# Expert phase of the MoE layer: side work moved from a queue to fixed steps, result write-back cut into stages, weight lookahead by split pieces, engine order kept as written

A Trainium2 kernel in Tile, reviewed for correctness before it was run.

## The reference

~~~python
import math
import jax, jax.numpy as jnp
from jax import lax
import numpy as np
D_MODEL = 1024
BATCH = 1
SEQ = 256
DEPTH = 2
GRID_W = 64
CTX_LEN = 256
CHUNK = 32
EPS = 1e-6
LB_FLOOR = 1e-30
MIX_WIDTH = D_MODEL
GLA_HEADS = 4
GLA_WIDTH = MIX_WIDTH // 2
GLA_DV = GLA_WIDTH // GLA_HEADS
GLA_DK = GLA_DV // 2
GLA_QK = GLA_HEADS * GLA_DK
GLA_GATE_RANK = 16
GLA_GATE_NORM = 16.0
HGRN_HEADS = 4
HGRN_WIDTH = MIX_WIDTH - GLA_WIDTH
HGRN_DV = HGRN_WIDTH // HGRN_HEADS
HGRN_DK = 128
HGRN_QK = HGRN_HEADS * HGRN_DK
IN_SPLITS = (GLA_QK, GLA_QK, GLA_WIDTH, GLA_WIDTH, GLA_GATE_RANK, GLA_GATE_RANK,
             HGRN_QK, HGRN_QK, HGRN_QK, HGRN_WIDTH, HGRN_WIDTH)
IN_WIDTH = sum(IN_SPLITS)
D_FF = 256 * math.ceil(8 * D_MODEL / 3 / 256)
N_EXPERTS = 8
TOP_K = 2
D_EXPERT = 7 * D_MODEL // 2
N_DENSE = (DEPTH + 1) // 2
N_MOE = DEPTH // 2
kernel_name = "hybrid_gla_hgrn2_moe_diffusion_block"
def rmsnorm(x, g):
    xf = x.astype(jnp.float32)
    y = xf * lax.rsqrt(jnp.mean(xf * xf, axis=-1, keepdims=True) + EPS)
    return (y * g.astype(jnp.float32)).astype(x.dtype)
def ada_rmsnorm(x, g, shift, scale):
    return rmsnorm(x, g) * (1 + scale) + shift
def to_heads(t, n_heads):
    b, l, _ = t.shape
    return t.reshape(b, l, n_heads, -1).transpose(0, 2, 1, 3)
def merge_heads(t):
    b, h, l, d = t.shape
    return t.transpose(0, 2, 1, 3).reshape(b, l, h * d)
def to_colmajor(t, rows):
    b, l, ch = t.shape
    return t.reshape(b, rows, GRID_W, ch).transpose(0, 2, 1, 3).reshape(b, l, ch)
def from_colmajor(t, rows):
    b, l, ch = t.shape
    return t.reshape(b, GRID_W, rows, ch).transpose(0, 2, 1, 3).reshape(b, l, ch)
def chunk_gla(q, k, v, log_f, s0):
    b_, h_, l_, _ = q.shape
    dv = v.shape[-1]
    n = l_ // CHUNK
    def blocks(t):
        return jnp.moveaxis(t.astype(jnp.float32).reshape(b_, h_, n, CHUNK, t.shape[-1]), 2, 0)
    lower_tri = jnp.tril(jnp.ones((CHUNK, CHUNK), dtype=bool))[:, :, None]
    def step(state, blk):
        qc, kc, vc, gc = blk
        b = jnp.cumsum(gc, axis=2)
        b_last = b[:, :, -1, :]
        o_inter = jnp.einsum('bhcd,bhde->bhce', qc * jnp.exp(b), state)
        diff = b[:, :, :, None, :] - b[:, :, None, :, :]
        decay = jnp.where(lower_tri, jnp.exp(jnp.where(lower_tri, diff, 0.0)), 0.0)
        scores = jnp.einsum('bhid,bhjd,bhijd->bhij', qc, kc, decay)
        o = o_inter + jnp.einsum('bhij,bhje->bhie', scores, vc)
        k_dec = kc * jnp.exp(b_last[:, :, None, :] - b)
        new_state = state * jnp.exp(b_last)[..., None] + jnp.einsum('bhcd,bhce->bhde', k_dec, vc)
        return new_state, o
    final, o = lax.scan(step, s0, (blocks(q), blocks(k), blocks(v), blocks(log_f)))
    o = jnp.moveaxis(o, 0, 2).reshape(b_, h_, l_, dv)
    return o, final
def bidir_recurrence(ctx_in, lat_in, n_heads, need_ctx):
    qc, kfc, kbc, vc, gfc, gbc = [to_heads(t, n_heads) for t in ctx_in]
    ql, kfl, kbl, vl, gfl, gbl = [to_heads(t, n_heads) for t in lat_in]
    flip = lambda t: jnp.flip(t, axis=2)
    b_, h_, _, dk = qc.shape
    s0 = jnp.zeros((b_, h_, dk, vc.shape[-1]), jnp.float32)
    o_cf, s_cf = chunk_gla(qc, kfc, vc, gfc, s0)
    o_cb, s_cb = chunk_gla(flip(qc), flip(kbc), flip(vc), flip(gbc), s0)
    o_lf, _ = chunk_gla(ql, kfl, vl, gfl, s_cf)
    o_lb, _ = chunk_gla(flip(ql), flip(kbl), flip(vl), flip(gbl), s_cb)
    o_lat = o_lf + flip(o_lb)
    o_ctx = (o_cf + flip(o_cb)) if need_ctx else None
    return o_ctx, o_lat
def hgrn_forget(f_pre, lb):
    f_pre = f_pre.astype(jnp.float32)
    log_lb = jnp.log(jnp.maximum(lb, LB_FLOOR))
    log_f = jnp.logaddexp(log_lb, jnp.log1p(-lb) + jax.nn.log_sigmoid(f_pre))
    k = (1.0 - lb) * jax.nn.sigmoid(-f_pre)
    return k, log_f
def project(h, w_in, gate_w2, gate_b, lb):
    p = h @ w_in
    offsets = np.cumsum(np.array(IN_SPLITS))[:-1].tolist()
    gq, gk, gv, gg, grf, grb, hq, hff, hfb, hv, hg = jnp.split(p, offsets, axis=-1)
    gla_q = gq * (GLA_DK ** -0.5)
    gla_lf = jax.nn.log_sigmoid((grf @ gate_w2[0] + gate_b[0]).astype(jnp.float32)) / GLA_GATE_NORM
    gla_lb = jax.nn.log_sigmoid((grb @ gate_w2[1] + gate_b[1]).astype(jnp.float32)) / GLA_GATE_NORM
    hq = jax.nn.silu(hq)
    hk_f, hlf_f = hgrn_forget(hff, lb[0])
    hk_b, hlf_b = hgrn_forget(hfb, lb[1])
    gla = (gla_q, gk, gk, gv, gla_lf, gla_lb)
    hgrn = (hq, hk_f, hk_b, hv, hlf_f, hlf_b)
    return gla, gg, hgrn, hg
def head_out(o, norm_g, dtype):
    return merge_heads(rmsnorm(o, norm_g).astype(dtype))
def token_mix(h_ctx, h_lat, w_in, gate_w2, gate_b, gla_g, hgrn_g, lb, w_out, need_ctx):
    rows = h_lat.shape[1] // GRID_W
    gla_c, gate_gla_c, hgrn_c, gate_hgrn_c = project(h_ctx, w_in, gate_w2, gate_b, lb)
    gla_l, gate_gla_l, hgrn_l, gate_hgrn_l = project(h_lat, w_in, gate_w2, gate_b, lb)
    o_gla_c, o_gla_l = bidir_recurrence(gla_c, gla_l, GLA_HEADS, need_ctx)
    hgrn_l_cm = tuple(to_colmajor(t, rows) for t in hgrn_l)
    o_hg_c, o_hg_l = bidir_recurrence(hgrn_c, hgrn_l_cm, HGRN_HEADS, need_ctx)
    dt = h_lat.dtype
    mix_l = jnp.concatenate([
        head_out(o_gla_l, gla_g, dt) * jax.nn.silu(gate_gla_l),
        from_colmajor(head_out(o_hg_l, hgrn_g, dt), rows) * jax.nn.silu(gate_hgrn_l)], axis=-1)
    y_lat = mix_l @ w_out
    y_ctx = None
    if need_ctx:
        mix_c = jnp.concatenate([
            head_out(o_gla_c, gla_g, dt) * jax.nn.silu(gate_gla_c),
            head_out(o_hg_c, hgrn_g, dt) * jax.nn.silu(gate_hgrn_c)], axis=-1)
        y_ctx = mix_c @ w_out
    return y_ctx, y_lat
def swiglu(h, w1, w3, w2):
    return (jax.nn.silu(h @ w1) * (h @ w3)) @ w2
def moe_swiglu(h, router, w1, w3, w2):
    b, l, d = h.shape
    t = h.reshape(b * l, d)
    logits = (t @ router).astype(jnp.float32)
    top_v, top_i = lax.top_k(logits, TOP_K)
    top_w = jax.nn.softmax(top_v, axis=-1)
    gates = jnp.sum(jax.nn.one_hot(top_i, N_EXPERTS, dtype=jnp.float32) * top_w[..., None], axis=1)
    gates = gates.astype(t.dtype)
    y = jnp.zeros_like(t)
    for e in range(N_EXPERTS):
        y = y + gates[:, e:e + 1] * swiglu(t, w1[e], w3[e], w2[e])
    return y.reshape(b, l, d)
def channel_mix(h, layer, ffn_w1, ffn_w3, ffn_w2, moe_router, moe_w1, moe_w3, moe_w2):
    i = layer // 2
    if layer % 2 == 0:
        return swiglu(h, ffn_w1[i], ffn_w3[i], ffn_w2[i])
    return moe_swiglu(h, moe_router[i], moe_w1[i], moe_w3[i], moe_w2[i])
def setup_inputs(seed: int = 0) -> dict:
    key = jax.random.key(seed)
    ks = jax.random.split(key, 24)
    nrm = lambda k, shape, s: jax.random.normal(k, shape, jnp.float32) * s
    D = D_MODEL
    return {
        "x": nrm(ks[0], (BATCH, SEQ, D), 1.0),
        "c": nrm(ks[1], (BATCH, D), 1.0),
        "ctx": nrm(ks[2], (BATCH, CTX_LEN, D), 1.0),
        "c_ctx": nrm(ks[3], (D,), 1.0),
        "w_mod": nrm(ks[4], (DEPTH, D, 6 * D), 0.5 * D ** -0.5),
        "b_mod": nrm(ks[5], (DEPTH, 6 * D), 0.01),
        "norm1_g": 1.0 + nrm(ks[6], (DEPTH, D), 0.05),
        "norm2_g": 1.0 + nrm(ks[7], (DEPTH, D), 0.05),
        "w_in": nrm(ks[8], (DEPTH, D, IN_WIDTH), D ** -0.5),
        "gla_gate_w2": nrm(ks[9], (DEPTH, 2, GLA_GATE_RANK, GLA_QK), GLA_GATE_RANK ** -0.5),
        "gla_gate_b": nrm(ks[10], (DEPTH, 2, GLA_QK), 0.1),
        "gla_norm_g": 1.0 + nrm(ks[11], (DEPTH, GLA_DV), 0.05),
        "hgrn_norm_g": 1.0 + nrm(ks[12], (DEPTH, HGRN_DV), 0.05),
        "hgrn_lb": 1.0 + nrm(ks[13], (DEPTH, 2, HGRN_QK), 0.1),
        "w_out": nrm(ks[14], (DEPTH, MIX_WIDTH, D), MIX_WIDTH ** -0.5),
        "ffn_w1": nrm(ks[15], (N_DENSE, D, D_FF), D ** -0.5),
        "ffn_w3": nrm(ks[16], (N_DENSE, D, D_FF), D ** -0.5),
        "ffn_w2": nrm(ks[17], (N_DENSE, D_FF, D), D_FF ** -0.5),
        "moe_router": nrm(ks[18], (N_MOE, D, N_EXPERTS), D ** -0.5),
        "moe_w1": nrm(ks[19], (N_MOE, N_EXPERTS, D, D_EXPERT), D ** -0.5),
        "moe_w3": nrm(ks[20], (N_MOE, N_EXPERTS, D, D_EXPERT), D ** -0.5),
        "moe_w2": nrm(ks[21], (N_MOE, N_EXPERTS, D_EXPERT, D), D_EXPERT ** -0.5),
        "final_norm_g": 1.0 + nrm(ks[22], (D,), 0.05),
    }
def reference(x, c, ctx, c_ctx, w_mod, b_mod, norm1_g, norm2_g, w_in, gla_gate_w2, gla_gate_b,
              gla_norm_g, hgrn_norm_g, hgrn_lb, w_out, ffn_w1, ffn_w3, ffn_w2, moe_router,
              moe_w1, moe_w3, moe_w2, final_norm_g):
    lb_soft = jax.nn.softmax(hgrn_lb.astype(jnp.float32), axis=0)
    lb_all = jnp.maximum(jnp.cumsum(lb_soft, axis=0) - lb_soft[0], 0.0)
    silu_c = jax.nn.silu(c)
    silu_cc = jax.nn.silu(c_ctx)
    for l in range(DEPTH):
        last = l == DEPTH - 1
        m_lat = jnp.split((silu_c @ w_mod[l] + b_mod[l])[:, None, :], 6, axis=-1)
        m_ctx = jnp.split(silu_cc @ w_mod[l] + b_mod[l], 6, axis=-1)
        h_lat = ada_rmsnorm(x, norm1_g[l], m_lat[0], m_lat[1])
        h_ctx = ada_rmsnorm(ctx, norm1_g[l], m_ctx[0], m_ctx[1])
        y_ctx, y_lat = token_mix(h_ctx, h_lat, w_in[l], gla_gate_w2[l], gla_gate_b[l],
                                 gla_norm_g[l], hgrn_norm_g[l], lb_all[l], w_out[l], not last)
        x = x + m_lat[2] * y_lat
        h_lat = ada_rmsnorm(x, norm2_g[l], m_lat[3], m_lat[4])
        x = x + m_lat[5] * channel_mix(h_lat, l, ffn_w1, ffn_w3, ffn_w2,
                                       moe_router, moe_w1, moe_w3, moe_w2)
        if not last:
            ctx = ctx + m_ctx[2] * y_ctx
            h_ctx = ada_rmsnorm(ctx, norm2_g[l], m_ctx[3], m_ctx[4])
            ctx = ctx + m_ctx[5] * channel_mix(h_ctx, l, ffn_w1, ffn_w3, ffn_w2,
                                               moe_router, moe_w1, moe_w3, moe_w2)
    return rmsnorm(x, final_norm_g)
_drawn_inputs = setup_inputs
def setup_inputs(seed=0):
    import zlib
    import numpy as np
    out = dict(_drawn_inputs(seed))
    spreads = {}
    factors = {'gla_gate_b': 5.952, 'gla_norm_g': 3.845, 'hgrn_norm_g': 4.35, 'hgrn_lb': 8.0}
    for name, (base, spread) in spreads.items():
        noise = np.random.default_rng([zlib.crc32(name.encode()), seed]).standard_normal(out[name].shape)
        drawn = base * np.exp(spread * noise) if base else spread * noise
        out[name] = __import__('jax').numpy.asarray(drawn.astype(out[name].dtype))
    for name, factor in factors.items():
        out[name] = (out[name] * factor).astype(out[name].dtype)
    return out
~~~

## The kernel before

This version passed the check below.

Parts that the change does not touch are left out, as marked.

~~~python
from contextlib import ExitStack
import concourse.bass as bass
from concourse import mybir
from concourse.bass import ds
F32 = mybir.dt.float32
F32R = mybir.dt.float32r
BF16 = mybir.dt.bfloat16
I32 = mybir.dt.int32
U8 = mybir.dt.uint8
AF = mybir.ActivationFunctionType
ALU = mybir.AluOpType
AX = mybir.AxisListType
PSUM = bass.MemoryType.PSUM
D, T, KT = 1024, 256, 8
W, R = 64, 4
NE, DE = 8, 3584
EPS = 1e-6
FT = 22
GROUPS = ((0, 8), (8, 16), (16, 22))
LAT, CTX, ALL = slice(0, 256), slice(256, 512), slice(0, 512)
SL = (LAT, CTX)
V_BMOD, V_N1, V_N2, V_GB, V_GLAG, V_HGG, V_LB, V_C, NV = 0, 96, 112, 128, 136, 138, 140, 156, 172
C_ID, C_ONE, C_TRI, C_IOTA, C_IOTH, C_EL, NC_ = 0, 128, 256, 384, 512, 640, 704
NBIG = 5
NPRE = 9
AHEAD = 2
EARLY = 1
def body(ctx, tc, I, out, dbg=None):
# ... lines 29 to 39 left out
    ACT, DVE, PE, SP = Queue(nc.scalar), Queue(nc.vector), Queue(nc.tensor), Queue(nc.sync)
    POOL = nc.gpsimd
    def pool(name, bufs=1, space=None, stack=ctx, side=None):
        kw = {} if space is None else {"space": space}
        if side:
            kw.update(side=side, reuse_waits="tile")
        return stack.enter_context(tc.tile_pool(name=name, bufs=bufs, **kw))
    cst = pool("cst")
# ... lines 48 to 51 left out
    def sb(p, shape, dt, tag, bufs=None):
        uid[0] += 1
        kw = {} if bufs is None else {"bufs": bufs}
        return p.tile(shape, dt, name=f"{tag}_{uid[0]}", tag=tag, **kw)
    BANKS = {"pj": 4, "pp": 2, "po": 2}
    def bank(tag):
        uid[0] += 1
        return ps.tile([128, 512], F32, name=f"{tag}_{uid[0]}", tag=tag, bufs=BANKS[tag])
# ... lines 60 to 82 left out
    plan, emitted, taken, limit, ahead = [], [], [0], [None], [AHEAD]
    def emit(src, a, b, whole=False):
        w = chunk(src() if callable(src) else src, a, b)
        m = (a + 1) // 2
# ... lines 87 to 100 left out
    def weights(a, b, src=None):
# ... lines 102 to 105 left out
        else:
            for _ in emit(src, a, b):
                taken[0] += 1
        def at(k, c=slice(0, b)):
            i = first + k // m
            n = i + ahead[0]
# ... lines 112 to 167 left out
    vec = cst.tile([128, NV], F32, name="vec")
    con = cst.tile([128, NC_], F32, name="con")
    hst = ExitStack()
    ph1 = pool("ph1", 1, stack=hst)
    xT = ph1.tile([128, KT, 512], F32, name="xT")
    msk = ph1.tile([128, 5, 32], I32, name="msk")
    gw2 = ph1.tile([32, 2, 2, 256], F32, name="gw2")
    cbc = ph1.tile([128, 2, D], F32, name="cbc")
    junk = ph1.tile([128, D], BF16, name="junk")
# ... lines 177 to 181 left out
    quarter = cst.tile([128, 128], F32, name="quarter")
    DVE.tensor_reduce(quarter[:, 0:1], ident.rearrange("p (g c) -> p c g", c=32)[:, 0:1], axis=AX.X, op=ALU.add)
    DVE.tensor_copy(quarter[:, 1:128], quarter[:, 0:1].to_broadcast([128, 127]))
    eps = cst.tile([128, 1], F32, name="eps")
    one = cst.tile([128, 1], F32, name="one")
    epsh = cst.tile([128, 1], F32, name="epsh")
# ... lines 188 to 190 left out
    mods = {(l, s): cst.tile([128, 48], F32, name=f"mod{l}{s}") for l in range(2) for s in range(2)}
# ... lines 192 to 250 left out
    hT = hp.tile([128, KT, 512], F32R, name="hh"), hp.tile([128, KT, 512], F32R, name="hl")
# ... lines 252 to 254 left out
    ccol = p0.tile([128, KT, 32], F32, name="ccol")
    sel = p0.tile([128, 2], F32, name="sel")
# ... lines 257 to 259 left out
    DVE.tensor_reduce(sel, ident.rearrange("p (g c) -> p c g", c=32)[:, 0:2], axis=AX.X, op=ALU.add)
    def start_weights(src, n, own=False):
        raw = sb(p0, [128, KT, n], F32, "raw", 1) if own else chunk(src, KT, n)
        if own:
# ... lines 264 to 319 left out
    lbt = ph1.tile([128, 2, 8], F32, name="lbt")
    lbm = ph1.tile([128, 2, 8], F32, name="lbm")
    omlb = ph1.tile([128, 2, 8], F32, name="omlb")
    lv = vec[:, V_LB:V_LB + 16].rearrange("p (l c) -> p l c", l=2)
    lmx = ph1.tile([128, 8], F32, name="lmx")
    lsm = ph1.tile([128, 8], F32, name="lsm")
# ... lines 326 to 396 left out
    def mix(l, hT, rp, fill, heads):
# ... lines 398 to 410 left out
        def values(perm, cs, between=None):
            v = sb(rp, [128, 4, 512], F32, "v", 2)
            for i, c in enumerate(cs):
                wt = weights(KT, 256)
                bs = [bank("pj") for _ in range(4)]
                for kh in range(2):
                    for tt in (2, 3, 0, 1):
                        c = slice(128 * tt, 128 * tt + 128)
                        h = perm if perm and tt < 2 else hT
                        for k in range(4 * kh, 4 * kh + 4):
                            mm3(bs[tt][:, 0:256], (h[0][:, k, c], h[1][:, k, c]), wt(k), k == 0, k == KT - 1)
                for tt in range(4):
                    ACT.activation(v[:, tt, 256 * i:256 * i + 256], bs[tt][:, 0:256], AF.Copy)
                fill()
                if i == 0 and between:
                    between()
            return v
        def rows(i, nh):
            return slice(128 // nh * i, 128 // nh * (i + 1))
        def recur(heads, perm, q0, kd, K, F, v, gcol):
            nh = len(heads)
            Q = sb(rp, [128, 2, 512], F32, "Q", 1)
            DVE.tensor_mul(Q[:, :, 0:nq], F[:, :, 0:nq], q0[:, None, 0:nq].to_broadcast([128, 2, nq]))
# ... lines 434 to 436 left out
            def keys(fn):
                if nh == 1:
                    kpad.reverse()
                    fn(kpad[0], slice(0, 128))
                    return kpad[0:1]
                for i in range(nh):
                    fn(kpad[i], rows(i, nh))
                return kpad
            def scores(kc, query, i, w, flip=0):
                b = bank("pp")
                for tt in range(nt):
                    for g in range(0, 128, w):
                        c = 128 * tt + g
                        mm(b[g:g + w, w * tt:w * tt + w], kc[:, c:c + w], query(c ^ flip, w), True, True)
                return b[:, 0:w * nt].rearrange("p (t c) -> p t c", c=w)
            def diag(kc, r):
                ACT.activation(kc[r, 0:nq], kd[r, 0:nq], AF.Copy)
            kc = [kd] if nh == 1 else keys(diag)
            for i in range(nh):
                ACT.activation(ptc[i][:, 0:nt], scores(kc[i], lambda c, w: q0[:, c:c + w], i, 32), AF.Copy)
            tf = F
            for lev in range(8):
                B = 1 << lev
                L = 512 // B
# ... lines 461 to 469 left out
                for i in range(nh):
                    if B < 32:
                        b = scores(kc[i], query, i, 32)
                        DVE.copy_predicated(ptc[i][:, 0:nt], msk[:, None, lev].to_broadcast([128, nt, 32]), b)
                    elif B == 32:
                        b = scores(kc[i], query, i, 64)
                        for g in range(2):
                            g = slice(64 * g, 64 * g + 64)
                            ACT.activation(ptd[i][g, 0:nt, g], b[g], AF.Copy)
                        for g in range(4):
                            g = slice(32 * g, 32 * g + 32)
                            POOL.tensor_copy(ptd[i][g, 0:nt, g], ptc[i][g, 0:nt])
                    elif B == 64:
                        b = scores(kc[i], query, i, 64, 64)
                        for g in range(2):
                            r, c = slice(64 * g, 64 * g + 64), slice(64 - 64 * g, 128 - 64 * g)
                            ACT.activation(ptd[i][r, 0:nt, c], b[r], AF.Copy)
                    else:
# ... lines 488 to 502 left out
            for d_ in range(2):
                for jt in range(2):
                    c = slice(128 * (2 * d_ + jt), 128 * (2 * d_ + jt) + 128)
                    PE.transpose(b[:, c], K[:, 1 - d_, 256 + 128 * jt:384 + 128 * jt], ident)
            ACT.activation(kT, b.rearrange("p (a c) -> p a c", a=4), AF.Copy)
            b = bank("po")
            for d_ in range(2):
                for i, h in enumerate(heads):
                    r = rows(i, nh)
                    for jt in range(2):
                        mm(b[r, 128 * d_:128 * d_ + 128], kT[:, 2 * d_ + jt, r],
# ... lines 514 to 516 left out
            S = spad
            for i in range(nh):
                r = rows(i, nh)
                ACT.activation(S[i][r], b[r, 0:256].rearrange("p (a c) -> p a c", a=2), AF.Copy)
            for i, h in enumerate(heads):
                dv = slice(128 * (h % 4), 128 * (h % 4) + 128)
                b = bank("po")
                for tt in range(nt):
                    c = slice(128 * tt, 128 * tt + 128)
                    mm(b[:, c], ptd[i][:, tt], v[:, tt, dv], True, False)
                    mm(b[:, c], ptx[i][:, tt ^ 1], v[:, tt ^ 1, dv], False, tt >= 2)
                    if tt < 2:
                        mm(b[:, c], Q[:, 1, c], S[i][:, 0], False, False)
                        mm(b[:, c], Q[:, 0, c], S[i][:, 1], False, True)
                sq = sb(rp, [128, 512], F32, "osq", 1)
                ss = sb(rp, [128, 4], F32, "oss", 2)[:, 0:nt]
# ... lines 533 to 539 left out
                for tt in range(nt):
                    c = slice(128 * tt, 128 * tt + 128)
                    PE.transpose(b[:, c], sq[:, c], ident)
                dst = [(mixT[:, h, 0:nq], b[:, 0:nq])]
                if perm:
                    dst = [(grid(mixT[:, h, LAT]), lin(b[:, LAT]))]
                    if nq > 256:
                        dst.append((mixT[:, h, CTX], b[:, CTX]))
                for o, x_ in dst:
                    ACT.activation(o, x_, AF.Copy, scale=gcol)
        kpad = [sb(rp, [128, 512], F32, f"kpad{i}", 1) for i in range(2)]
        spad = [sb(rp, [128, 2, 128], F32, f"spad{i}", 1) for i in range(2)]
        for i in range(2):
            POOL.memset(kpad[i][64 * (1 - i):64 * (1 - i) + 64], 0.0)
            POOL.memset(spad[i][64 * (1 - i):64 * (1 - i) + 64], 0.0)
        first = (CTX, LAT)
        b = heads[0] if heads else linear(weights(KT, 128), KT, (ALL,), hT, first)[0]
        gr = sb(rp, [32, 512], F32, "kT", 1)
        ACT.activation(gr, b[0:32, :], AF.Copy)
        bk = heads[1:3] if heads else proj(0, (ALL, ALL), first)
        def gla_forget():
            Fs = [sb(rp, [128, 2, 512], F32, "F", 2) for _ in range(2)]
            es = [sb(rp, [128, 4, 128], F32, t, 2).rearrange("p a b -> p (a b)") for t in ("ptd", "ptd", "ptx", "ptx")]
            units = [(u, d_, Fs[u][:, 1 - d_], es[2 * u + d_]) for u in range(2) for d_ in range(2)]
            for u, d_, f, e in units:
                b = bank("pj")
                for s in SL:
                    mm(b[:, s], gw2[:, l, d_, 128 * u:128 * u + 128], gr[:, s], True, True)
                bias = vec[:, V_GB + 4 * l + 2 * d_ + u:V_GB + 4 * l + 2 * d_ + u + 1]
                DVE.tensor_scalar(f, b, bias, None, op0=ALU.add)
# ... lines 570 to 581 left out
        for u, b in enumerate(bk):
            K = sb(rp, [128, 2, 512], F32, "K", 2)
            for d_ in range(2):
                for o, i_ in parts(K[:, d_], b, 512):
                    ACT.activation(o, i_, AF.Copy)
            ks.append(K)
        qs = []
        for u, b in enumerate(heads[3:5] if heads else proj(1, (qt, qt))):
            q0 = sb(rp, [128, 512], F32, "q0", 2)
            for o, i_ in parts(q0, b, nq):
                ACT.activation(o, i_, AF.Copy, scale=0.125)
            qs.append(q0)
        hp_ = sb(rp, [128, 2, KT, T], F32R, "mixT", 1)
        for i in range(2):
# ... lines 596 to 602 left out
        fgs = []
        v = values((hp_[:, 0], hp_[:, 1]), (2, 3), lambda: fgs.extend(gla_forget()))
        mixT = sb(rp, [128, KT, 512], F32, "mixT", 1)
        glag = vec[:, V_GLAG + l:V_GLAG + l + 1]
        hgg = vec[:, V_HGG + l:V_HGG + l + 1]
        for u in range(2):
            K = ks[u]
            kd = sb(rp, [128, 512], F32, "kd", 1)
            DVE.tensor_add(kd[:, 0:nq], K[:, 0, 0:nq], K[:, 1, 0:nq])
            recur([2 * u, 2 * u + 1], True, qs[u], kd, K, fgs[u], v, glag)
        v = values(None, (4, 5))
        qs = []
        for h in range(4):
            F = sb(rp, [128, 2, 512], F32, "F", 2)
            K = sb(rp, [128, 2, 512], F32, "K", 2)
            for d_, b in enumerate(proj((6, 8, 9, 11)[h], (ALL, ALL))):
                f, k_ = F[:, 1 - d_], K[:, 1 - d_]
                i_ = 4 * d_ + h
# ... lines 621 to 626 left out
            if h % 2 == 0:
                for b in proj((7, None, 10)[h], (qt, qt)):
                    q0 = sb(rp, [128, 512], F32, "q0", 2)
                    ACT.activation(q0[:, 0:nq], b[:, 0:nq], AF.Sigmoid)
                    DVE.tensor_mul(q0[:, 0:nq], q0[:, 0:nq], b[:, 0:nq])
                    qs.append(q0)
            recur([4 + h], False, qs[h], kd, K, F, v, hgg)
        for c in range(4):
            for j, b in enumerate(proj(12 + c, (qt, qt))):
                g = sb(rp, [128, 512], F32, "q0", 2)
                ACT.activation(g[:, 0:nq], b[:, 0:nq], AF.Silu)
# ... lines 638 to 643 left out
    def mix_layer(l):
        with ExitStack() as st:
            rp = pool(f"rp{l}", 1, stack=st, side="right")
            todo = list(range(16, 40)) if l == 0 else []
            def fill():
                if todo:
                    mod_tile(rp, 0, todo.pop(0))
            mixT = mix(l, hT, rp, fill, heads if l == 0 else None)
            while todo:
                fill()
            if dbg:
# ... lines 655 to 658 left out
    def w_out(l, s, then=None):
        for c in range(4):
            wt = weights(KT, 256)
            for j, b in enumerate(linear(wt, KT, (SL[s],) * 2, hT)):
                residual(l, 2, 2 * c + j, b, s)
            if then:
                then(c)
    def ffn_up(fp, f, f0, aT, order):
        b1 = linear(weights(KT, 256), KT, (ALL,) * 2, hT, order)
        b3 = linear(weights(KT, 256), KT, (ALL,) * 2, hT, order)
        for j in range(2):
            a = sb(fp, [128, 512], F32, "a", 2)
            ACT.activation(a, b1[j], AF.Silu)
            DVE.tensor_mul(a, a, b3[j])
            split(aT[0][:, f - f0 + j], aT[1][:, f - f0 + j], a)
    def ffn_down(g, ss, aT, fill):
        nf = GROUPS[g][1] - GROUPS[g][0]
        tok = ALL if len(ss) == 2 else SL[ss[0]]
        for c in range(4):
            w2 = weights(nf, 256)
            for j, b in enumerate(linear(w2, nf, (tok,) * 2, aT)):
                for s in ss:
                    residual(0, 5, 2 * c + j, b, s)
            fill(3)
    mix_layer(0)
    with ExitStack() as st:
        p = pool("n0", 1, stack=st, side="right")
        w_out(0, 1)
        pieces = norm_pieces(p, 0, 1, 1, hT)
        w_out(0, 0, lambda c: [next(pieces, 0) for _ in range(3)])
        norm(p, 0, 0, 1, hT)
    if dbg:
        dbg("x0a", xT)
    with ExitStack() as st:
        fp = pool("fp", 1, stack=st, side="right")
        todo = [(0, j) for j in range(40, 48)] + [(1, j) for j in range(48)]
        def fill(n):
            for _ in range(n):
                if todo:
                    mod_tile(fp, *todo.pop(0))
        for g, (f0, f1) in enumerate(GROUPS):
            aT = (sb(fp, [128, 8, 512], F32R, "ah", 2), sb(fp, [128, 8, 512], F32R, "al", 2))
            for f in range(f0, f1, 2):
                ffn_up(fp, f, f0, aT, (CTX, LAT) if f == 0 else None)
                fill(3)
            if f1 < FT:
                ffn_down(g, (1, 0), aT, fill)
        p = pool("n1", 1, stack=st, side="right")
        ffn_down(g, (1,), aT, fill)
        pieces = norm_pieces(p, 1, 1, 0, hT)
        ffn_down(g, (0,), aT, lambda n: [next(pieces, 0) for _ in range(3)])
        norm(p, 1, 0, 0, hT)
    if dbg:
        dbg("x0b", xT)
    mix_layer(1)
    xp = pool("xp", 1, side="right")
    pre = pool("pre", NPRE, side="right")
    spx = pool("spx", 1, side="right")
    x2t = xp.tile([128, 2, D], F32, name="x2t")
    m5 = xp.tile([128, D], F32, name="m5")
    rt = xp.tile([128, KT, NE], F32, name="rt")
    rta = xp.tile([128, KT, NE], F32, name="rta")
    amp = xp.tile([128, KT], F32, name="amp")
    L = xp.tile([128, 2, NE], F32, name="L")
    lb = xp.tile([128, NE], F32, name="lb")
    lbd = xp.tile([8, NE], F32, name="lbd")
    blT = xp.tile([8, T], F32, name="blT")
    ssq = xp.tile([128, 2, 4], F32, name="ssq")
    ss = xp.tile([128, 2], F32, name="ss2")
    bins = xp.tile([128, 2, 128], BF16, name="bins")
# ... lines 729 to 736 left out
    DVE.tensor_mul(lbd, ident[0:8, 0:8], b[0:8, 0:1].to_broadcast([8, 8]))
    mm(b[:, 8:16], ones[0:8, :], lbd, True, True)
    DVE.tensor_copy(lb, b[:, 8:16])
    for k in range(KT):
# ... lines 741 to 767 left out
    with tc.issue_after(turned.ins):
        for k4 in range(2):
            b = bank("pj")
            for i in range(4):
                mm(b[:, 128 * i:128 * i + 128], ones, m5[:, 512 * k4 + 128 * i:512 * k4 + 128 * i + 128], True, True)
            ACT.activation(m5[:, 512 * k4:512 * k4 + 512], b, AF.Copy)
    hst.close()
    mp = pool("mp", 1, side="left")
    late = pool("late", 1, side="left")
    raw_ring.update(n=0, pools=[(raws, 2), (pre, NPRE), (late, 1)])
    spl_ring.update(n=0, pools=[(spl, 3), (spx, 1)])
    gt = mp.tile([128, 2, NE, NE], F32, name="gt")
    eq = mp.tile([128, 2, NE, NE], F32, name="eq")
    mask = mp.tile([128, 2, NE], BF16, name="mask")
    ex = mp.tile([128, 2, NE], F32, name="ex")
    sm = mp.tile([128, 2], F32, name="sm")
    posm = mp.tile([128, 2, NE], F32, name="posm")
    gates = mp.tile([128, 2, NE], F32, name="gates")
# ... lines 786 to 792 left out
    rank = mp.tile([128, 2, NE], F32, name="rank")
# ... lines 794 to 796 left out
    tri, unit = bins[:, 1], bins[:, 0]
    mm(b[:, 0:8], tri, mask[:, 0], True, True)
    mm(b[:, 8:16], unit, mask[:, 0], True, False)
    mm(b[:, 8:16], tri, mask[:, 1], False, True)
    mm(b[:, 16:24], unit, mask[:, 0], True, False)
    mm(b[:, 16:24], unit, mask[:, 1], False, True)
    counts = b[:, 16:24]
    DVE.scalar_tensor_tensor(posm, b[:, 0:16].rearrange("p (t e) -> p t e", t=2), 1.0, mask, op0=ALU.add, op1=ALU.mult)
    placed = DVE.tensor_scalar(posm, posm, -1.0, None, op0=ALU.add)
    def onehot(pos, widths):
        P = sb(mp, [128, 2, 256], F32R, "P", 1)
        o = 0
        for i, w in enumerate(widths):
            iota = C_IOTA if w == 128 else C_IOTH
            DVE.tensor_tensor(P[:, :, o:o + 128], con[:, None, iota:iota + 128].to_broadcast([128, 2, 128]),
# ... lines 812 to 814 left out
    def spread(P, o, tag):
        PT = sb(mp, [128, T], F32R, tag, 2)
        b = bank("pp")
        for tt in range(2):
            PE.transpose(b[:, 128 * tt:128 * tt + 128], P[:, tt, o:o + 128].bitcast(F32), ident)
        ACT.activation(PT, b[:, 0:256], AF.Copy)
        return PT
    xgs, hot, back = {}, {}, {}
    hot[0] = onehot([posm[:, :, 0:1]], [128])
    htk = (mp.tile([128, 2, D], F32R, name="htkh"), mp.tile([128, 2, D], F32R, name="htkl"))
    with tc.issue_after(placed.ins):
        for q in range(4):
            c = slice(256 * q, 256 * q + 256)
            for tt in range(2):
                ACT.activation(htk[0][:, tt, c], x2t[:, tt, c], AF.Copy, scale=r2[:, tt:tt + 1])
# ... lines 830 to 835 left out
    def gather(dst, k0, P, dve=0):
        n = 128 + (64 if len(dst) == 2 else 0)
        b = bank("pp").rearrange("p (a c) -> p a c", a=2)[:, :, 0:n]
        for a in range(2):
# ... lines 840 to 844 left out
        for a in range(2):
# ... lines 846 to 848 left out
            else:
                ACT.activation(t[:, a], b[:, a, 0:128], AF.Identity, scale=amp[:, k:k + 1], bias=shift[:, k:k + 1])
            if len(dst) == 2:
                ACT.activation(dst[1][:, k], b[:, a, 128:192], AF.Identity, scale=amp[:, k:k + 1], bias=shift[:, k:k + 1])
        return split(dst[0][0][:, k0:k0 + 2], dst[0][1][:, k0:k0 + 2], t)
# ... lines 854 to 857 left out
    with tc.issue_after(placed.ins):
        for _ in range(3):
            next(feeder, 0)
    cnt = mp.tile([128, NE], F32, name="cnt")
    key = mp.tile([128, NE], F32, name="key")
    cmp_ = mp.tile([128, NE, NE], F32, name="cmp")
    place = mp.tile([128, NE, NE], F32, name="place")
    rk = mp.tile([128, NE], F32, name="rk")
    cap = mp.tile([128, NE], F32, name="cap")
    most = mp.tile([128, 1], F32, name="most")
    mosti = mp.tile([128, 1], I32, name="mosti")
    who = mp.tile([128, NE], F32, name="who")
    whoi = mp.tile([128, NE], I32, name="whoi")
    posr = mp.tile([128, 2, NE], F32, name="posr")
    posx = mp.tile([128, 2, NE], F32, name="posx")
    gater = mp.tile([128, 2, NE], F32, name="gater")
    seq = con[:, C_IOTA:C_IOTA + NE]
    sq8 = [128, NE, NE]
    def by_rank(dst, src):
        DVE.tensor_mul(gt, src[:, :, None, :].to_broadcast(sh4), place[:, None].to_broadcast(sh4))
        DVE.tensor_reduce(dst, gt, axis=AX.X, op=ALU.add)
    def order_experts():
        DVE.tensor_copy(cnt, counts)
        DVE.scalar_tensor_tensor(key, cnt, 8.0, seq, op0=ALU.mult, op1=ALU.subtract)
# ... lines 882 to 888 left out
        by_rank(posr, posm)
        DVE.tensor_scalar(cap, rk, NBIG - 0.5, 64.0, op0=ALU.is_lt, op1=ALU.mult)
        DVE.tensor_scalar(cap, cap, 64.0, None, op0=ALU.add)
        DVE.tensor_sub(posx, posm, cap[:, None, :].to_broadcast([128, 2, NE]))
        DVE.tensor_sub(cnt, cnt, cap)
        DVE.tensor_reduce(most, cnt, axis=AX.X, op=ALU.max)
        DVE.tensor_scalar(most, most, 128.0, None, op0=ALU.add)
        DVE.tensor_copy(mosti, most)
        for r in range(1, NE):
            chosen[r] = nc.values_load(whoi[0:1, r:r + 1], engines=(mybir.EngineType.SP,), min_val=0, max_val=NE - 1)
    def route():
        DVE.tensor_reduce(sm, L, axis=AX.X, op=ALU.max)
        DVE.tensor_sub(ex, L, sm[:, :, None].to_broadcast([128, 2, NE]))
        ACT.activation(ex, ex, AF.Exp)
# ... lines 903 to 910 left out
            for m in range(2):
                wt = tuple(t[:, 512 * m:512 * m + 512] for t in ws(k))
                mm3(hs[m], (xg[0][:, k], xg[1][:, k]), wt, k == 0, k == KT - 1)
        a = sb(mp, [128, 512], F32, "a", 3)
        ACT.activation(a, hs[0], AF.Silu)
        DVE.tensor_mul(a, a, hs[1])
        return a
    def up_small(ws, xg):
        b = bank("pj")
        for k in range(KT):
            w, = ws(k)
            w = w.rearrange("p (m j c) -> p j m c", m=2, j=2)
            for j in range(2):
                mm(b[64 * j:64 * j + 64], xg[:, k], w[:, j], k == 0, k == KT - 1)
        a = sb(mp, [128, 512], F32, "a", 3)[:, 0:256]
        ACT.activation(a, b[:, 0:256], AF.Silu)
        DVE.tensor_mul(a, a, b[:, 256:512])
        return a
    def turn_big(a):
        b = bank("pp")
        for f in range(4):
            PE.transpose(b[:, 128 * f:128 * f + 128], a[:, 128 * f:128 * f + 128], ident)
        aT = sb(mp, [128, 4, 128], F32R, "aTh", 1), sb(mp, [128, 4, 128], F32R, "aTl", 1)
        split(aT[0], aT[1], b.rearrange("p (a c) -> p a c", a=4))
        return aT
    def turn_small(a):
        b = bank("pp")
        for i in range(2):
            PE.transpose(b[:, 128 * i:128 * i + 128], a[:, 128 * i:128 * i + 128], ident)
        aT = sb(mp, [128, 2, 128], F32, "aT", 1)
        ACT.activation(aT, b[:, 0:256].rearrange("p (a c) -> p a c", a=2), AF.Copy)
        return aT
    def down_big(ws, c, aT, ys, split_last=False):
        order = [(f, i) for f in range(4) for i in range(2)]
        if split_last:
            order.sort(key=lambda t: t[1])
        for f, i in order:
            wt = tuple(t[:, 512 * i:512 * i + 512] for t in ws(f))
            mm3(ys[i], (aT[0][:, f], aT[1][:, f]), wt, c == 0 and f == 0, c == 6 and f == 3)
    def down_small(ws, c, aT, ys):
        for f in range(4):
            w, = ws(f)
            for i in range(2):
                mm(ys[64 * i:64 * i + 64], aT[:, f % 2, 64 * (f // 2):64 * (f // 2) + 64], w[:, 512 * i:512 * i + 512],
                   c == 0 and f == 0, c == 6 and f == 3)
    def finish(b, cuts):
        y = sb(mp, [128, 2, 512], F32R, "y", 1)
        t = sb(mp, [128, 512], F32, "a", 3)
        for rows, i in cuts:
            DVE.tensor_mul(t[rows], b[rows], m5[rows, 512 * i:512 * i + 512])
        split(y[:, 0], y[:, 1], t)
        return y
    def spill(y, rows, pt, gate, i):
        o = slice(512 * i, 512 * i + 512)
        for tt in range(2):
            t = pt[rows, 128 * tt:128 * tt + 128]
            b = bank("pp")
            mm(b, t, y[rows, 0], True, False)
            mm(b, t, y[rows, 1], False, True)
            DVE.scalar_tensor_tensor(x2t[:, tt, o], b, gate(tt), x2t[:, tt, o], op0=ALU.mult, op1=ALU.add)
    def scatter_big(ys, pt, gate, i):
        rows = slice(0, 128)
        spill(finish(ys[i], [(rows, i)]), rows, pt, gate, i)
    def gate_of(r):
        return lambda tt: gater[:, tt, r:r + 1]
    def members(g):
        return [g] + ([g + NBIG - 1] if 0 < g < NE - NBIG + 1 else [])
    def open_group(g):
        if len(members(g)) == 2:
            hot[g] = onehot([posr[:, :, g:g + 1], posr[:, :, g + NBIG - 1:g + NBIG]], [128, 64])
            xgs[g], xgs[g + NBIG - 1] = big_tiles(), small_tile()
        else:
            hot[g] = onehot([posr[:, :, g:g + 1]], [128])
            xgs[g] = big_tiles()
    def gather_group(g, k):
        gather([xgs[r] for r in members(g)], k, hot[g])
    def back_group(g):
        for i, r in enumerate(members(g)):
            back[r] = spread(hot[g], 128 * i, ("PTa", "PTb")[i])
    fs = mp.tile([128, 2, 2], F32, name="fs")
    fr = mp.tile([128, 2], F32, name="fr")
    def finish_out():
        z = sb(raws, [128, 2, D], F32, "w")
        tc.keep_in_program_order(ACT.preload_act_table_set("abs_reciprocal_sqrt_and_small"))
        for i in range(2):
            o = slice(512 * i, 512 * i + 512)
            for tt in range(2):
                ACT.activation(sb(mp, [128, 512], F32, "a", 3), x2t[:, tt, o], AF.Square, accum_out=fs[:, i, tt:tt + 1])
                DVE.tensor_mul(z[:, tt, o], x2t[:, tt, o], gf[:, o])
        DVE.tensor_add(fr, fs[:, 0], fs[:, 1])
        r = rsqrt_act(mp, fr, [128, 2], D)
        for tt in range(2):
            if tt == 0:
                DVE.tensor_scalar(z[:, tt], z[:, tt], r[:, tt:tt + 1], None, op0=ALU.mult)
            else:
                ACT.activation(z[:, tt], z[:, tt], AF.Copy, scale=r[:, tt:tt + 1])
            SP.dma_start(out[128 * tt:128 * tt + 128], z[:, tt])
    def held(fn, *args):
        with tc.issue_after(gathered[0].ins), tc.issue_after(gathered[1].ins):
            fn(*args)
    def taken_pieces(n):
        first = taken[0]
        taken[0] += n
        def at(k):
            i = first + k
            m = i + ahead[0]
            while len(emitted) <= m and next(feeder, 0) is None:
                pass
            return tuple(x[:, 0] for x in emitted[i])
        return at
    held(order_experts)
    side = [lambda: held(route), lambda: back_group(0)]
    for g in range(1, NBIG):
        side += [lambda g=g: open_group(g)]
        side += [lambda g=g, k=k: gather_group(g, k) for k in range(0, KT, 2)]
        side += [lambda g=g: back_group(g)]
        if g < NBIG - 1:
            side += [None] * 12
    urgent = []
    acc = {}
    def close(r):
        if r < NBIG:
            for i in range(2):
                urgent.append(lambda i=i: scatter_big(acc[r], back[r], gate_of(r), i))
        else:
            def both():
                half = [slice(0, 64), slice(64, 128)]
                y = finish(acc[r], [(half[i], i) for i in range(2)])
                urgent[0:0] = [lambda i=i: spill(y, half[i], back[r], gate_of(r), i) for i in range(2)]
            urgent.append(both)
    def lower(r, c, aT, final=False):
        if c == 0:
            acc[r] = [bank("po") for i in range(2)] if r < NBIG else bank("pj")
        if r < NBIG:
            down_big(taken_pieces(4), c, aT, acc[r], final)
        else:
            down_small(taken_pieces(4), c, aT, acc[r])
        if c == 6:
            close(r)
    prev = None
    gf = None
    for n, (r, c) in enumerate(steps):
        if n == len(steps) - 6:
            gf = sb(mp, [128, KT, 128], F32R, "xgh", 2).rearrange("p a b -> p (a b)").bitcast(F32)
            SP.dma_start(gf, I["fg"].partition_broadcast(128))
        a = (up_big if r < NBIG else up_small)(taken_pieces(KT), xgs[r])
        if prev is not None:
            lower(*prev)
        prev = (r, c, (turn_big if r < NBIG else turn_small)(a))
        for _ in range(2):
            if urgent:
                urgent.pop(0)()
            elif side:
                f = side.pop(0)
                if f:
                    f()
    lower(*prev, True)
    while urgent:
        urgent.pop(0)()
    finish_out()
    rv = nc.values_load(mosti[0:1, 0:1], min_val=0, max_val=256)
    with tc.If(rv > 128):
        with tc.For_i(0, NE, 1) as e:
            pe = sb(mp, [128, 2, 1], F32, "pe", 1)
            ge = sb(mp, [128, 2, 1], F32, "ge", 1)
            for tt in range(2):
                DVE.tensor_copy(pe[:, tt], posx[:, tt, ds(e, 1)])
                DVE.tensor_copy(ge[:, tt], gates[:, tt, ds(e, 1)])
            P = onehot([pe], [128])
            xg = big_tiles()
            for k in range(0, KT, 2):
                gather((xg,), k, P)
            PT = spread(P, 0, "PTa")
            def dyn(n, c):
                return I[n][ds(e, 1), c].rearrange("o p a b -> p (o a) b")
            def fetch(n, first, tiles):
                at = [weights(2, D, dyn(n, first + j)) for j in range(tiles)]
                return lambda k: tuple(x for x in at[k // 2](k % 2))
            ys = [bank("po") for i in range(2)]
            for c in range(7):
                a = up_big(fetch("mw13", 4 * c, 4), xg)
                down_big(fetch("mw2", 2 * c, 2), c, turn_big(a), ys)
            for i in range(2):
                scatter_big(ys, PT, lambda tt: ge[:, tt], i)
        finish_out()
def pack(x):
    import numpy as np
    def f(n):
        return np.asarray(x[n])
    def cols(w, n):
        k, m = w.shape
        return w.reshape(k // 128, 128, m // n, n).transpose(2, 1, 0, 3)
    def colvec(v):
        return v.reshape(-1, 128).T
    def tokT(a):
        return a.T.reshape(KT, 128, T).transpose(1, 0, 2)
    A = {}
    lat = f("x").reshape(R, W, D).transpose(1, 0, 2).reshape(T, D)
    A["xT"], A["ctxT"] = tokT(lat), tokT(f("ctx").reshape(T, D))
    A["c"], A["c_ctx"] = f("c").reshape(D), f("c_ctx").reshape(D)
    wm = f("w_mod")
    A["wmod"] = wm.transpose(0, 2, 1).reshape(2, 48, 128, D)
    A["wgroup"] = wm[0, :, 0:2 * D].reshape(2, 4, 128, 2, 4, 256).transpose(4, 0, 2, 1, 3, 5).reshape(4, 2, 128, 4, 512)
    bm = f("b_mod")
    A["vecs"] = np.concatenate(
        [colvec(bm[0]), colvec(bm[1])]
        + [colvec(f(n)[l]) for n in ("norm1_g", "norm2_g") for l in range(2)]
        + [colvec(f("gla_gate_b")[l, d]) for l in range(2) for d in range(2)]
        + [colvec(f(n)[l]) for n in ("gla_norm_g", "hgrn_norm_g") for l in range(2)]
        + [colvec(f("hgrn_lb")[l, d]) for l in range(2) for d in range(2)]
        + [np.stack([f(n).reshape(KT, 128).T for n in ("c", "c_ctx")], axis=2).reshape(128, 16)], axis=1)
    i = np.arange(128)
    con = [np.eye(128), np.ones((128, 128)), i[:, None] < i[None, :], np.tile(i, (128, 1)), np.tile(i % 64, (128, 1)),
           np.tile((np.arange(8)[None, :] < np.arange(8)[:, None]).reshape(1, 64), (128, 1))]
    masks = []
    i = i % 32
    for B in (1, 2, 4, 8, 16):
        masks.append((i[:, None] // (2 * B) == i[None, :32] // (2 * B)) & (i[:, None] // B != i[None, :32] // B))
    A["masks"] = np.stack(masks, axis=1).astype(np.int32)
    A["consts"] = np.concatenate(con, axis=1).astype(np.float32)
    g2 = f("gla_gate_w2")
    gp = np.zeros((32, 2, 2, 256), np.float32)
    for d in range(2):
        gp[16 * d:16 * d + 16, :, d] = g2[:, d].transpose(1, 0, 2)
    A["gw2"] = gp
    win, gr = [], []
    for l in range(2):
        w = f("w_in")[l]
        g = np.zeros((D, 128), np.float32)
        g[:, 0:32] = w[:, 1536:1568]
        gr.append(cols(g, 128)[0])
        blocks = [w[:, 256:512], w[:, 0:256], w[:, 512:1024], w[:, 3104:3616]]
        def tile(o, h):
# ... lines 1144 to 1148 left out
        blocks += [w[:, 1024:1536], w[:, 3616:4128]]
        win.append(cols(np.concatenate(blocks, axis=1), 256))
    A["win"], A["wgr"] = np.stack(win), np.stack(gr)
    A["wout"] = np.stack([cols(f("w_out")[l], 256) for l in range(2)])
    A["fw1"], A["fw3"] = cols(f("ffn_w1")[0], 256), cols(f("ffn_w3")[0], 256)
    for g, (f0, f1) in enumerate(GROUPS):
        A[f"fw2_{g}"] = cols(f("ffn_w2")[0][128 * f0:128 * f1], 256)
    A["router"] = f("moe_router")[0].reshape(KT, 128, NE).transpose(1, 0, 2)
# ... lines 1157 to 1161 left out
def kernel(**inputs):
# ... lines 1163 to 1166 left out
    A = pack(inputs)
    nc = bacc.Bacc("TRN2", target_bir_lowering=False, num_devices=1)
    I = {k: nc.dram_tensor(f"in_{k}", v.shape, mybir.dt.from_np(v.dtype), kind="ExternalInput").ap() for k, v in A.items()}
    out = nc.dram_tensor("out_0", (T, D), F32, kind="ExternalOutput").ap()
# ... lines 1171 to 1177 left out
~~~

## The change

The expert loop should issue its work in a planned order instead of leaving the order to the scheduler. Routing, gathers, one-hot transposes and scatters get fixed step numbers in the tables `before` and `after`, and `strict[0]` keeps each engine in program order during the loop. `weigh` empties an expert's accumulators as soon as its last down-projection is issued, while `halves` and `spill` follow one or two steps later so that TensorE need not wait for them. The weight feeder now keeps three split pieces ahead, looking past the small experts' unsplit pieces.

~~~diff
--- before.py
+++ after.py
@@ -952,13 +952,15 @@
             w, = ws(f)
             for i in range(2):
                 mm(ys[64 * i:64 * i + 64], aT[:, f % 2, 64 * (f // 2):64 * (f // 2) + 64], w[:, 512 * i:512 * i + 512],
                    c == 0 and f == 0, c == 6 and f == 3)
-    def finish(b, cuts):
-        y = sb(mp, [128, 2, 512], F32R, "y", 1)
+    def weigh(b, cuts):
         t = sb(mp, [128, 512], F32, "a", 3)
         for rows, i in cuts:
             DVE.tensor_mul(t[rows], b[rows], m5[rows, 512 * i:512 * i + 512])
+        return t
+    def halves(t):
+        y = sb(mp, [128, 2, 512], F32R, "y", 1)
         split(y[:, 0], y[:, 1], t)
         return y
     def spill(y, rows, pt, gate, i):
         o = slice(512 * i, 512 * i + 512)
@@ -967,11 +969,10 @@
             b = bank("pp")
             mm(b, t, y[rows, 0], True, False)
             mm(b, t, y[rows, 1], False, True)
             DVE.scalar_tensor_tensor(x2t[:, tt, o], b, gate(tt), x2t[:, tt, o], op0=ALU.mult, op1=ALU.add)
-    def scatter_big(ys, pt, gate, i):
-        rows = slice(0, 128)
-        spill(finish(ys[i], [(rows, i)]), rows, pt, gate, i)
+    every = slice(0, 128)
+    half = [slice(0, 64), slice(64, 128)]
     def gate_of(r):
         return lambda tt: gater[:, tt, r:r + 1]
     def members(g):
         return [g] + ([g + NBIG - 1] if 0 < g < NE - NBIG + 1 else [])
@@ -1012,62 +1013,72 @@
         first = taken[0]
         taken[0] += n
         def at(k):
             i = first + k
-            m = i + ahead[0]
-            while len(emitted) <= m and next(feeder, 0) is None:
+            while (len(emitted) <= i or sum(len(x) == 2 for x in emitted[i + 1:]) < 3) and next(feeder, 0) is None:
                 pass
             return tuple(x[:, 0] for x in emitted[i])
         return at
-    held(order_experts)
-    side = [lambda: held(route), lambda: back_group(0)]
+    first = {}
+    for n, (r, c) in enumerate(steps):
+        first.setdefault(r, n)
+    before, after = {}, {}
+    def at_step(table, n, f):
+        table.setdefault(n, []).append(f)
+    at_step(before, 0, order_experts)
+    at_step(after, 0, lambda: back_group(0))
+    at_step(before, 1, route)
     for g in range(1, NBIG):
-        side += [lambda g=g: open_group(g)]
-        side += [lambda g=g, k=k: gather_group(g, k) for k in range(0, KT, 2)]
-        side += [lambda g=g: back_group(g)]
-        if g < NBIG - 1:
-            side += [None] * 12
-    urgent = []
+        n = 1 if g == 1 else 1 + max(first[r] + (6 if r < 2 else 0) for r in (g - 1, NBIG + g - 2))
+        n = n if g < 3 else 1 + max(steps.index((g - 2, 6)), steps.index((NBIG + g - 3, 6)) if g < NBIG - 1 else 0)
+        at_step(before, n, lambda g=g: open_group(g))
+        for k in range(0, KT, 2):
+            at_step(after, n + k // 4 if g == 1 else n + k // 2, lambda g=g, k=k: gather_group(g, k))
+        at_step(after, n + 4, lambda g=g: back_group(g))
     acc = {}
-    def close(r):
+    def close(n, r):
         if r < NBIG:
+            ts = [weigh(acc[r][i], [(every, i)]) for i in range(2)]
             for i in range(2):
-                urgent.append(lambda i=i: scatter_big(acc[r], back[r], gate_of(r), i))
+                y = []
+                at_step(before, n + 1 + i, lambda i=i, y=y: y.append(halves(ts[i])))
+                at_step(after, n + 1 + i, lambda i=i, y=y: spill(y[0], every, back[r], gate_of(r), i))
         else:
-            def both():
-                half = [slice(0, 64), slice(64, 128)]
-                y = finish(acc[r], [(half[i], i) for i in range(2)])
-                urgent[0:0] = [lambda i=i: spill(y, half[i], back[r], gate_of(r), i) for i in range(2)]
-            urgent.append(both)
-    def lower(r, c, aT, final=False):
+            t = weigh(acc[r], [(half[i], i) for i in range(2)])
+            y = []
+            at_step(before, n + 1, lambda: y.append(halves(t)))
+            for i in range(2):
+                at_step(after, n + 1, lambda i=i: spill(y[0], half[i], back[r], gate_of(r), i))
+    def lower(n, r, c, aT, final=False):
         if c == 0:
             acc[r] = [bank("po") for i in range(2)] if r < NBIG else bank("pj")
         if r < NBIG:
             down_big(taken_pieces(4), c, aT, acc[r], final)
         else:
             down_small(taken_pieces(4), c, aT, acc[r])
         if c == 6:
-            close(r)
+            close(n, r)
+    strict[0] = True
     prev = None
-    gf = None
     for n, (r, c) in enumerate(steps):
         if n == len(steps) - 6:
             gf = sb(mp, [128, KT, 128], F32R, "xgh", 2).rearrange("p a b -> p (a b)").bitcast(F32)
             SP.dma_start(gf, I["fg"].partition_broadcast(128))
         a = (up_big if r < NBIG else up_small)(taken_pieces(KT), xgs[r])
+        for f in before.pop(n, []):
+            f()
         if prev is not None:
-            lower(*prev)
+            lower(n, *prev)
         prev = (r, c, (turn_big if r < NBIG else turn_small)(a))
-        for _ in range(2):
-            if urgent:
-                urgent.pop(0)()
-            elif side:
-                f = side.pop(0)
-                if f:
-                    f()
-    lower(*prev, True)
-    while urgent:
-        urgent.pop(0)()
+        for f in after.pop(n, []):
+            f()
+    lower(len(steps), *prev, True)
+    for n in range(len(steps), len(steps) + 3):
+        for table in (before, after):
+            for f in table.pop(n, []):
+                f()
+    assert not before and not after
+    strict[0] = False
     finish_out()
     rv = nc.values_load(mosti[0:1, 0:1], min_val=0, max_val=256)
     with tc.If(rv > 128):
         with tc.For_i(0, NE, 1) as e:
@@ -1090,9 +1101,9 @@
             for c in range(7):
                 a = up_big(fetch("mw13", 4 * c, 4), xg)
                 down_big(fetch("mw2", 2 * c, 2), c, turn_big(a), ys)
             for i in range(2):
-                scatter_big(ys, PT, lambda tt: ge[:, tt], i)
+                spill(halves(weigh(ys[i], [(every, i)])), every, PT, lambda tt: ge[:, tt], i)
         finish_out()
 def pack(x):
     import numpy as np
     def f(n):
~~~

## The check

The check is the build for the chip, then a run in the instruction-level simulator with its race detector on. The run must end, and the outputs must be finite and agree with the reference within bounds. The ways it can end:

A. it passes
B. a data race: two accesses to the same memory (SBUF, PSUM or DRAM) that nothing orders, a PSUM bank conflict among them
C. a semaphore race: a wait that different increments can meet, or an increment or clear that is not ordered with a wait and can change what the wait sees
D. deadlock or hang: instructions wait on each other for ever, whether the build finds the cycle, the simulator stops, or the run times out
E. NaN or inf turns up in an output or on the way
F. wrong values: finite, but they differ from the reference by more than the check allows
G. a read of memory that was never written or still holds another tile's data, or an access out of bounds
H. the build refuses the kernel: no space, an operand or instruction that the hardware rules do not allow, or a check of the builder such as low-precision accumulation
I. the chip stops the program with an error

## The review, before the run

The arithmetic is unchanged. `weigh`, `halves` and `spill` are the old `finish` and `scatter_big` cut apart, with the same operands. Tile still orders the data accesses, so the risk is slots. Under `strict[0] = True` an instruction that waits for a slot holds everything behind it on its engine. A tag that fits its `bufs` when lifetimes are counted in written order is therefore safe.

Checked and found safe:
- Split ring, 3 + 1 slots: piece `i` plus three ahead is four.
- Raw ring, 2 + 9 + 1 slots: with big and small steps alternating, a small run is 12 pieces or 6 raw tiles. Two more raw tiles cover the big pieces beyond it.
- `po`: `close` issues both `weigh` calls before the next big expert takes banks at `c == 0`.
- `pp`: inside the loop each user's evacuation is written directly after its matmuls, and `counts`, filled before the loop, is read in `order_experts` at step 0.
- `pj`: two banks for a big up, one for a small up and one small accumulator fit four.
- `P`: every `back_group` at `n + 4` precedes the next `open_group`.
- `PTa`, two slots: `back[2]` is written after expert 0's spills. `back[3]` and `back[4]` come two or more steps after the spills that free their slots.
- `xgh`: groups 3 and 4 open after `steps.index((g - 2, 6))`, so the old tile has been read. `gf` comes after expert 3.
- `gater` is filled at step 1, long before the first spill.
- `order_experts` now follows step 0's up-projection. The first use of `chosen[r]` for r ≥ 1 lies dozens of pieces later.
- Table ends: the last close is at step 56 and fills at most 57 and 58, which `range(len(steps), len(steps) + 3)` drains.
- `strict` is not defined in the lines shown. It presumably belongs to `Queue`.

The doubtful tag is `y`, declared `sb(mp, [128, 2, 512], F32R, "y", 1)` with one slot. The old queue ran `finish` and its spills together, and a small expert's two spills went to the front with `urgent[0:0]`. Two `y` tiles were never live at once.

Now a big expert closed at step n writes `y` in `before[n+1]` and `before[n+2]`, and reads it in `after[n+1]` and `after[n+2]`. A small expert closed at m writes in `before[m+1]` and reads in `after[m+1]`. These collide exactly when m = n + 1.

`steps` is not shown. The pairs from `members(g)` suggest (1,c),(5,c) alternating after the seven steps of expert 0. Then (1,6) is step 19 and closes at 20, while (5,6) is step 20 and closes at 21. `before[22]` holds `halves(ts[1])` and then `halves(t)`, and the spill of the first `y` stands only in `after[22]`.

The second `halves` needs the slot that this spill frees. Between them in TensorE's order stands `lower`, the down-projection of (2,0). The lookahead during the preceding small up-projection has split its pieces 0, 1 and 2.

Piece 3 is split inside `lower`, behind the blocked `halves`. `split` appears to use ScalarE and VectorE, since `held` orders work after both `gathered[0]` and `gathered[1]`. If the weight split uses either engine, TensorE waits for piece 3, piece 3 waits for the second `y`, and that `y` waits for TensorE's spill. That is a slot cycle which the build would report.

The `a` tag does not break here: `ts[1]`, the small `t` and the new `a` are exactly three.

If each pair runs small first, or the small experts are spread so that no small close directly follows a big one, the collision vanishes and nothing else found would fail. The taking of `max` over both members' first steps hints that the small one comes second.

The place that deserves the least trust is the single `y` slot across neighbouring closes in `close`.

Chances: A 0.37, B 0.02, C 0.01, D 0.48, E 0.01, F 0.03, G 0.02, H 0.05, I 0.01.

Forecast: D.

## The result

The version deadlocked.

~~~text
DeadlockException: Deadlock detected!
Tile y_2073_13230 (needed by I-13231, InstActivation from kernel.py::37) is waiting for a slot of tag 'y' of pool 'mp' (bufs=1); all of that tag's slots are held by y_2072_13227.
Tile w_2132_13479 (needed by I-13480, InstDMACopy from kernel.py::37) is waiting for a slot of tag 'w' of pool 'pre' (bufs=9); all of that tag's slots are held by w_2068_13212, w_2078_13245, w_2079_13247, w_2080_13249, w_2081_13251, w_2082_13253, w_2087_13275, w_2105_13366, w_2110_13388.
If the tiles on a line above must be live at the same time, raise bufs= for their tag or give some of them another tag.
  line 1182, in kernel: with tile.TileContext(nc) as tc:
~~~

## The repair

A later version passed the same check. Against the failing version:

~~~diff
--- before.py
+++ after.py
@@ -1012,76 +1012,77 @@
     def taken_pieces(n):
         first = taken[0]
         taken[0] += n
         def at(k):
             i = first + k
             while (len(emitted) <= i or sum(len(x) == 2 for x in emitted[i + 1:]) < 3) and next(feeder, 0) is None:
                 pass
             return tuple(x[:, 0] for x in emitted[i])
         return at
-    first = {}
-    for n, (r, c) in enumerate(steps):
-        first.setdefault(r, n)
     before, after = {}, {}
     def at_step(table, n, f):
         table.setdefault(n, []).append(f)
     at_step(before, 0, order_experts)
     at_step(after, 0, lambda: back_group(0))
     at_step(before, 1, route)
+    n = -4
     for g in range(1, NBIG):
-        n = 1 if g == 1 else 1 + max(first[r] + (6 if r < 2 else 0) for r in (g - 1, NBIG + g - 2))
-        n = n if g < 3 else 1 + max(steps.index((g - 2, 6)), steps.index((NBIG + g - 3, 6)) if g < NBIG - 1 else 0)
+        free = [(g - 2, 6)] + ([(NBIG + g - 3, 6)] if 3 <= g < NE - NBIG + 1 else [])
+        n = max([n + 5] + [1 + steps.index(t) for t in free if t[0] >= 0])
+        assert all(n + 4 <= steps.index((r, 0)) for r in members(g)), (g, n)
         at_step(before, n, lambda g=g: open_group(g))
         for k in range(0, KT, 2):
             at_step(after, n + k // 4 if g == 1 else n + k // 2, lambda g=g, k=k: gather_group(g, k))
         at_step(after, n + 4, lambda g=g: back_group(g))
-    acc = {}
-    def close(n, r):
+    acc, jobs = {}, []
+    def close(r):
         if r < NBIG:
-            ts = [weigh(acc[r][i], [(every, i)]) for i in range(2)]
             for i in range(2):
-                y = []
-                at_step(before, n + 1 + i, lambda i=i, y=y: y.append(halves(ts[i])))
-                at_step(after, n + 1 + i, lambda i=i, y=y: spill(y[0], every, back[r], gate_of(r), i))
+                jobs.append((r, weigh(acc[r][i], [(every, i)]), [(every, i)]))
         else:
-            t = weigh(acc[r], [(half[i], i) for i in range(2)])
-            y = []
-            at_step(before, n + 1, lambda: y.append(halves(t)))
-            for i in range(2):
-                at_step(after, n + 1, lambda i=i: spill(y[0], half[i], back[r], gate_of(r), i))
-    def lower(n, r, c, aT, final=False):
+            jobs.append((r, weigh(acc[r], [(half[i], i) for i in range(2)]), [(half[i], i) for i in range(2)]))
+    def scatter():
+        if not jobs:
+            return lambda: None
+        r, t, cuts = jobs.pop(0)
+        y = halves(t)
+        def rest():
+            for rows, i in cuts:
+                spill(y, rows, back[r], gate_of(r), i)
+        return rest
+    def lower(r, c, aT, final=False):
         if c == 0:
             acc[r] = [bank("po") for i in range(2)] if r < NBIG else bank("pj")
         if r < NBIG:
             down_big(taken_pieces(4), c, aT, acc[r], final)
         else:
             down_small(taken_pieces(4), c, aT, acc[r])
         if c == 6:
-            close(n, r)
+            close(r)
     strict[0] = True
     prev = None
     for n, (r, c) in enumerate(steps):
         if n == len(steps) - 6:
             gf = sb(mp, [128, KT, 128], F32R, "xgh", 2).rearrange("p a b -> p (a b)").bitcast(F32)
             SP.dma_start(gf, I["fg"].partition_broadcast(128))
+        rest = scatter()
         a = (up_big if r < NBIG else up_small)(taken_pieces(KT), xgs[r])
         for f in before.pop(n, []):
             f()
         if prev is not None:
-            lower(n, *prev)
+            lower(*prev)
         prev = (r, c, (turn_big if r < NBIG else turn_small)(a))
+        rest()
         for f in after.pop(n, []):
             f()
-    lower(len(steps), *prev, True)
-    for n in range(len(steps), len(steps) + 3):
-        for table in (before, after):
-            for f in table.pop(n, []):
-                f()
+    lower(*prev, True)
+    while jobs:
+        scatter()()
     assert not before and not after
     strict[0] = False
     finish_out()
     rv = nc.values_load(mosti[0:1, 0:1], min_val=0, max_val=256)
     with tc.If(rv > 128):
         with tc.For_i(0, NE, 1) as e:
             pe = sb(mp, [128, 2, 1], F32, "pe", 1)
             ge = sb(mp, [128, 2, 1], F32, "ge", 1)
             for tt in range(2):
~~~

## Which parts matter

Each of these was run through the same check:

- only the part of the repair at lines 1030 to 1032 (from `for g in range(1, NBIG):`) of the failing version: deadlocked, as before
- the repair without its part at lines 1021 to 1023 (from `first = {}`) of the failing version: passed the check

## Why

The fault is a single-slot tile shared by write-backs that `close` places on overlapping steps. `halves` takes `y = sb(mp, [128, 2, 512], F32R, "y", 1)`, and its slot is not free until the spills of that tile have read it.

For a big expert closed at step n, `close` puts `halves` into `before[n+1]` and `before[n+2]`, and the spills into `after[n+1]` and `after[n+2]`. For a small expert closed at m, `halves` goes into `before[m+1]` and the spills into `after[m+1]`. One close alone holds one `y` at a time. If m = n + 1, `before[n+2]` runs `halves(ts[1])` and then `halves(t)`, with both sets of spills still to come in `after[n+2]`.

The tile names support this. Holder y_2072 and waiter y_2073 have consecutive `uid` values. `sb` and `bank` both raise `uid`, and `spill` calls `bank("pp")`, so no spill stands between the two allocations. The two halves of one big close would have such a spill between them, so the tiles come from different closes.

In code order the events are:
1. `halves` writes y_2072.
2. `halves` writes y_2073, first with an InstActivation, which cannot start.
3. `lower` issues the down-projection of the previous step, and the turn follows.
4. The spills in `after` read y_2072.

Under `strict[0] = True` ScalarE cannot pass the blocked activation. TensorE must go through step 3 before step 4. The feeder also splits weight pieces inside `lower`, behind that activation. If those splits use ScalarE, as the split of `y` does, the matmuls wait for pieces that wait for y_2073, y_2073 waits for the spill of y_2072, and that spill waits for the matmuls.

The second line of the message fits as a consequence. w_2132 comes later in code than both `y` tiles, and eight of its nine listed holders were allocated after y_2073. Their readers therefore come later in code than the blocked activation. The message does not say what TensorE itself was waiting for.

In the repair, `close` issues `weigh` and appends the rest of the work to `jobs`. Each step calls `rest = scatter()` once, which pops one job, if there is one, and runs `halves` once. `rest()` then writes all spills of that tile in the same step, before the next step's `scatter()`. A big close followed by a small close inside the loop becomes three jobs on three steps. The written order is `y`, its spills, next `y`, its spills, and `bufs` stays 1. This is a cure, because the overlapping lifetimes are gone.

The tag `a` also fits its three slots: after a big and then a small close inside the loop the live tiles are the second `weigh` result, the current `a`, and the small `weigh` result.

The runs of parts divide the rest. The new group placement from `for g in range(1, NBIG):` alone still deadlocked, so it does not by itself remove the deadlock. Keeping the lines from `first = {}` in the full repair still passed, so removing them is only tidying. The change to `close`, `scatter` and the loop is therefore what the cure needs. Whether it suffices with the old group placement was not run.

Giving `y` two slots, as the message suggests, would attack the same overlap. That was not run, and the free space in `mp` is not known.

Also open: `steps`, `strict` and the body of `split` are not printed, so the loop trip and the engine of the weight splits are inferred. Whether the failing order would build without `strict[0] = True` was not run.

## On a chip

The build stops with this error, so no program reaches a chip and no wrong values can arise from it. If the same circular order were issued by hand with semaphores, the chip would hang too: the Trainium skill's "Debugging Trainium Hangs" page names an unsatisfiable set of dependencies or semaphore waits as a cause of kernel hangs.

## The review in hindsight

The review named the cause and the letter. The deciding step was to work out both closing schedules as step numbers and intersect them: "These collide exactly when m = n + 1", and then "`before[22]` holds `halves(ts[1])` and then `halves(t)`, and the spill of the first `y` stands only in `after[22]`." It also saw why the old queue was safe, through `urgent[0:0]`.

The message confirms the collision by the consecutive tile numbers, and it confirms ScalarE for the split of `y`. It confirms neither the concrete step numbers, which rest on a guessed `steps`, nor that TensorE waited for "piece 3". The review marked the guess about `steps` and made the weight split's engine a condition, so there is no real flaw in that.

## What to carry to other kernels

When work moves from a queue to fixed step numbers, write down for every tag the steps at which a tile is written and last read, and intersect the schedules of neighbouring producers, not only the trips of one. For a tag with one slot, check that the last reader of each tile stands in code before the first writer of the next, above all when engines keep written order. A FIFO that writes one tile and all its readers per step gives that order by construction, as the repaired version shows with the slot count unchanged.
